# A change to a kernel

A Trainium2 kernel in raw Bass. Each change is traced through the code before it is run; then its result is given, and at the end why.

## The inputs

From the reference program:

~~~python
D_MODEL = 1024
BATCH = 1
SEQ = 512
DEPTH = 1
CTX_LEN = 256
GRID_W = 64
EPS = 1e-6
N_ATTN_HEADS = 8
ATTN_DH = 64
ATTN_DV = 2 * ATTN_DH
ATTN_QK_DIM = N_ATTN_HEADS * 2 * ATTN_DH
ATTN_V_DIM = N_ATTN_HEADS * ATTN_DV
ATTN_SCALE = ATTN_DH ** -0.5
ATTN_QBLOCK = 128
ROPE_THETA = 10000.0
ROPE_AXIS_DIM = ATTN_DH // 2
D_SSD = D_MODEL
SSD_HEADDIM = 64
SSD_HEADS = D_SSD // SSD_HEADDIM
SSD_GROUPS = 4
SSD_HPG = SSD_HEADS // SSD_GROUPS
SSD_STATE = 128
SSD_CONV_W = 3
SSD_CHUNK = 64
XBC_DIM = D_SSD + 2 * SSD_GROUPS * SSD_STATE
IN_SPLITS = (ATTN_QK_DIM, 2 * ATTN_QK_DIM, 2 * ATTN_QK_DIM + ATTN_V_DIM, 2 * ATTN_QK_DIM + ATTN_V_DIM + D_SSD, 2 * ATTN_QK_DIM + ATTN_V_DIM + D_SSD + XBC_DIM, 2 * ATTN_QK_DIM + ATTN_V_DIM + D_SSD + XBC_DIM + 2 * SSD_HEADS)
IN_COLS = IN_SPLITS[-1] + 2 * D_MODEL
N_EXPERTS = 64
EXPERT_FF = 256
SHARED_FF = 256
TOP_K = 8
N_EXPERT_GROUPS = 8
TOPK_GROUPS = 4
ROUTED_SCALE = 2.5
MOE_BLOCK = 128
DEPTH_2 = 2
N_MIXERS = 2
def setup_inputs(seed=0):
    out = dict(first_inputs(seed))
    for name, value in second_inputs(seed + 1).items():
        if name != "x":
            out[name + "_2"] = value
    return out
def setup_inputs(seed=0):
    import zlib
    import numpy as np
    out = dict(_drawn_inputs(seed))
    spreads = {}
    factors = {'lam_k2': 2.834,
     'd_skip': 2.707,
     'attn_norm_2': 2.748,
     'ffn_norm_2': 2.686,
     'a_q_norm_2': 8.0,
     'a_k_norm_2': 8.0,
     'b_gate_bias_f_2': 4.282,
     'b_gate_bias_b_2': 3.745,
     'b_out_norm_2': 6.084}
    for name, (base, spread) in spreads.items():
        noise = np.random.default_rng([zlib.crc32(name.encode()), seed]).standard_normal(out[name].shape)
        drawn = base * np.exp(spread * noise) if base else spread * noise
        out[name] = jnp.asarray(drawn.astype(out[name].dtype))
    for name, factor in factors.items():
        out[name] = (out[name] * factor).astype(out[name].dtype)
    return out
~~~

## The kernel

This version passes the check below. Parts that the changes do not touch are left out, as marked.

~~~python
from contextlib import ExitStack
import concourse.bass as bass
from concourse import mybir
from concourse.alu_op_type import AluOpType as ALU
ACT = mybir.ActivationFunctionType
AX = mybir.AxisListType
F32 = mybir.dt.float32
F32R = mybir.dt.float32r
BF16 = mybir.dt.bfloat16
I32 = mybir.dt.int32
U32 = mybir.dt.uint32
P = 128
D = 1024
KT = D // P
# ... lines 15 to 22 left out
E_N, E_F = 64, 256
MAXBLK = T * 8 // P + E_N
# ... lines 25 to 30 left out
ARENA = 40960
CHW = 2048
CH_ADA = 0
CH_QKV = CH_ADA + 2 * D // 256
CH_MOD = CH_QKV + 12
CH_XBC = CH_MOD + 4 * D // 256
CH_Z = CH_XBC + 8
CH_MERGE = CH_Z + 4
CH_OUT = CH_MERGE + 16
CH_SH = CH_OUT + 4
CH_DIL = CH_SH + 3
CH_DILO = CH_DIL + 36
CH_FF0 = CH_DILO + 4
CH_GLA = CH_FF0 + 33
CH_GLAR = CH_GLA + 8
# ... lines 46 to 52 stand in the diff
def _cols():
    at = 0
    for name, n in [("cc", 16), ("b_ada", 48), ("g_pre_mix", 8), ("g_post_mix", 8), ("g_pre_ffn", 8),
                    ("g_post_ffn", 8), ("g_subln", 1), ("conv_w", 48), ("conv_b", 16), ("d_skip", 8),
                    ("g_ssd", 8), ("attn_norm", 16), ("ffn_norm", 16), ("a_q_norm", 3), ("a_k_norm", 3),
                    ("b_out_norm", 8), ("lam", 256), ("dt_bias", 32), ("a_log", 32), ("router_bias", 64)]:
        VEC[name] = (at, n)
        at += n
    return at
NVEC = _cols()
CONSTS = ["ident", "ones", "rot", "pair", "triu", "tril", "triu_strict", "gtriu", "gtril"]
BLOCK1_SEMS = (
    "mod", "mod_turned", "ada_rows", "ada_turned", "ada_silu", "lam_exp", "lam_dots", "da_bias", "da_diff", "da_exp", "da_head", "da_ln", "da_max", "da_norm", "da_recip", "da_rstd",
    "da_scores", "da_sq", "da_ss", "da_turn", "da_turned", "da_values", "dt_abs", "dt_diff", "dt_ln",
    "dt_raw", "dt_sums", "dta", "qk_cos", "qk_out", "qk_raw", "qk_rot", "qk_sin", "ssd_btok", "ssd_bturn",
# ... lines 68 to 79 left out
def two_blocks(nc, wstream, x_t, ctx_t, vecs, consts, rope_t, gmask_t, dmask_t, iota_t, w_dt, w_router,
               we_gu, we_down, w_z, w_gate_fb, xs, ys, x_saved, out_t, dbg, stop):
    ctx = ExitStack()
    with ctx:
# ... lines 84 to 86 left out
        def sem(name):
            if name in BLOCK2_SEMS:
                name = BLOCK1_SEMS[BLOCK2_SEMS.index(name)]
            if name not in made:
                made[name] = ctx.enter_context(nc.semaphore(name))
            return made[name]
        ring_at = (nc.sbuf_base + 31) // 32 * 32
        ring = sb("ring", [P, NSLOT, CHW])
        ring_r = [nc.alloc_sbuf_tensor_at(f"ring_r{i}", [P, CHW], F32R, offset=ring_at + 4 * CHW * i)
                  for i in range(NSLOT)]
        arena_at = (nc.sbuf_base + 31) // 32 * 32
        arena = sb("arena", [P, ARENA])
        arena_r = [nc.alloc_sbuf_tensor_at(f"arena_r{i}", [P, CHW], F32R, offset=arena_at + 4 * CHW * i)
                   for i in range(ARENA // CHW)]
# ... lines 101 to 106 left out
        wrt = sb("wrt", [P, KT, E_N])
# ... lines 108 to 116 left out
        def view(at, *dims):
# ... lines 118 to 120 left out
            ap = arena[:, at:at + n]
# ... lines 122 to 125 left out
            return ap
        def rounded(at, n):
            assert at % CHW + n <= CHW
            return arena_r[at // CHW][:, at % CHW:at % CHW + n]
        def rounded_rows(at, rows):
            return [rounded(at + T * i, T) for i in range(rows)]
        def split(ap, *dims):
            if len(dims) == 2:
                return ap.rearrange("p (a b) -> p a b", b=dims[1])
            return ap.rearrange("p (a b c) -> p a b c", b=dims[1], c=dims[2])
        def v(name, a=0, n=None):
            at, m = VEC[name]
            return vec[:, at + a:at + a + (m if n is None else n)]
        C = {name: cst[:, i, :] for i, name in enumerate(CONSTS)}
        XT = view(0, KT, T)
# ... lines 141 to 147 stand in the diff
            def __init__(self, eng, name):
                self.eng, self.sem, self.n = eng, sem(name), 0
            def __call__(self, ins):
                ins.then_inc(self.sem, 1)
                self.n += 1
                self.eng.wait_ge(self.sem, self.n)
        def arrived(pe, c):
            pe.wait_ge(sem(f"slot{c % NSLOT}_full"), 16 * (c // NSLOT + 1))
        def wtile(c, k, j, n=P):
            return ring[:, c % NSLOT, k * 256 + j * P:k * 256 + j * P + n]
        def chunk_done(ins):
            ins.then_inc(sem("chunk_done"), 1)
        def load_exp_ln(act):
            act.preload_act_table_set("natural_log_exp_and_others")
        def run_of(c):
            return max(first for first in RUNS if first <= c)
        def whalf(c, part):
            first = run_of(c)
            if first in LO_APART:
                return rounded(WHL + (c - first) % 2 * 2 * CHW + part * CHW, CHW)
            return ring_r[c % NSLOT][:, :] if part else rounded(HI_AT[first][(c - first) % 2], CHW)
        def chunk_hi(act, c):
            arrived(act, c)
            if c - 2 >= run_of(c):
                act.wait_ge(sem("chunk_done"), c - 1)
            act.activation(whalf(c, 0), ring[:, c % NSLOT, :], ACT.Copy).then_inc(sem("chunk_hi"), 1)
        def chunk_lo(pool, c):
            pool.wait_ge(sem("chunk_hi"), SPLIT.index(c) + 1)
            pool.tensor_tensor(whalf(c, 1), ring[:, c % NSLOT, :], whalf(c, 0).bitcast(F32),
                               ALU.subtract).then_inc(sem("chunk_lo"), 1)
        def halves_ready(pe, c):
            pe.wait_ge(sem("chunk_lo"), SPLIT.index(c) + 1)
        def product(pe, out, c, at, rhs, start, stop, n=P):
            hi, lo = (whalf(c, part)[:, at:at + n] for part in range(2))
            pe.matmul(out, hi, rhs[0], start=start, stop=False)
            pe.matmul(out, hi, rhs[1], start=False, stop=False)
            return pe.matmul(out, lo, rhs[0], start=False, stop=stop)
        NLOAD = 9
        def ada_sync(sp):
            for dst, src in ((vec[:, :], vecs), (cst[:, :, :], consts), (XT, x_t), (view(R, KT, TC), ctx_t),
# ... lines 188 to 190 left out
                sp.dma_start(dst, src).then_inc(sem("loaded"), 16)
        def ada_scalar(act):
# ... lines 193 to 196 left out
            act.wait_ge(sem("chunk_done"), CH_ADA + 8)
            act.activation(ADA_OUT, ADA_ROWS, ACT.Copy).then_inc(sem("ada_rows"), 1)
        ADA_ROWS, ADA_OUT = pf[0:2, 0:2 * D], HT.rearrange("p a b -> p (a b)")[0:2, 0:2 * D]
        def ada_tensor(pe):
            pe.wait_ge(sem("ada_silu"), 1)
            for n in range(8):
                c = CH_ADA + n
                arrived(pe, c)
                for k in range(KT):
                    mm = pe.matmul(ADA_ROWS[:, n * 256:n * 256 + 256], cs[:, k, :], wtile(c, k, 0, 256),
                                   start=(k == 0), stop=(k == KT - 1))
                chunk_done(mm)
# ... lines 209 to 213 left out
        def ada_vector(dve):
# ... lines 215 to 222 left out
            link(dve.tensor_tensor(small[:, 4:5], small[:, 3:4], small[:, 2:3], ALU.subtract))
# ... lines 224 to 239 left out
        phases.append(dict(scalar=ada_scalar, tensor=ada_tensor, vector=ada_vector))
# ... lines 241 to 243 left out
        def norm(src, n, dst=None, scale=None, shift=None, residual=None, halves=None):
# ... lines 245 to 251 left out
            def scalar(act):
                load_exp_ln(act)
                for k in range(KT):
                    if k >= 2:
                        act.wait_ge(sem("norm_summed"), 8 * m + k - 1)
                    act.activation(sq[k % 2], src[:, k, :], ACT.Square).then_inc(sem("norm_sq"), 1)
# ... lines 258 to 261 left out
                if halves is not None:
                    for k in range(KT):
                        act.wait_ge(sem("norm_scaled"), 8 * m + k + 1)
                        act.activation(halves[0][k], tmp[k % 2], ACT.Copy).then_inc(sem("norm_out"), 1)
                elif dst is not None:
                    for k in range(KT):
                        act.wait_ge(sem("norm_scaled"), 8 * m + k + 1)
                        if shift is None:
                            act.activation(dst[:, k, :], tmp[k % 2], ACT.Copy).then_inc(sem("norm_out"), 1)
# ... lines 271 to 281 left out
            def vector(dve):
                def low(k):
                    dve.wait_ge(sem("norm_out"), 8 * m + k + 1)
                    dve.tensor_tensor(halves[1][k], tmp[k % 2], halves[0][k].bitcast(F32),
                                      ALU.subtract).then_inc(sem("norm_lo"), 1)
                dve.wait_ge(sem("norm_rstd"), m + 1)
                if halves is not None:
                    for k in range(KT):
# ... lines 290 to 292 left out
                        dve.scalar_tensor_tensor(tmp[k % 2], src[:, k, :], scale(k), rs, ALU.mult,
# ... lines 294 to 297 left out
                for k in range(KT):
                    if dst is not None:
                        if k >= 2:
                            dve.wait_ge(sem("norm_out"), 8 * m + k - 1)
                        if shift is None:
                            dve.scalar_tensor_tensor(tmp[k % 2], src[:, k, :], scale(k), rs, ALU.mult,
                                                     ALU.mult).then_inc(sem("norm_scaled"), 1)
                        else:
                            dve.tensor_tensor(tmp[k % 2], src[:, k, :], rs, ALU.mult).then_inc(sem("norm_scaled"), 1)
                    else:
                        dve.scalar_tensor_tensor(tmp[k % 2], src[:, k, :], scale(k), rs, ALU.mult,
# ... lines 309 to 311 left out
            phases.append(dict(scalar=scalar, tensor=tensor, vector=vector))
        HC = view(R, KT, TC)
        norm(XT, T, HT, lambda k: gain[:, A1 + k:A1 + k + 1], lambda k: mod[:, k, 0:1])
        norm(HC, TC, HC, lambda k: gain[:, A1 + 8 + k:A1 + 9 + k], lambda k: mod[:, k, 1:2])
        O1 = view(R + 2048, H1, T)
# ... lines 317 to 320 left out
        def acc(n):
            return pf[:, (n % 2) * 1536:(n % 2) * 1536 + 1536]
        def qkv_tensor(pe):
# ... lines 324 to 331 left out
            for ch in range(12):
                c = CH_QKV + ch
                a = acc(ch)
                arrived(pe, c)
                if ch >= 2:
                    pe.wait_ge(sem("qk_raw"), ch - 1)
                if ch < 8:
                    for j in range(2):
                        for k in range(KT):
                            mm = pe.matmul(a[:, j * 512:j * 512 + 512], wtile(c, k, j), HT[:, k, :],
                                           start=(k == 0), stop=(k == KT - 1))
                        if ch >= 4:
                            for k in range(KT):
                                mm = pe.matmul(a[:, 1024 + j * 256:1280 + j * 256], wtile(c, k, j), HC[:, k, :],
                                               start=(k == 0), stop=(k == KT - 1))
                else:
                    for t in range(AT):
                        for k in range(KT):
                            lhs = HC[:, k, t * P:t * P + P] if t < 2 else HT[:, k, (t - 2) * P:(t - 1) * P]
                            mm = pe.matmul(a[:, t * 256:t * 256 + 256], lhs, wtile(c, k, 0, 256),
                                           start=(k == 0), stop=(k == KT - 1))
                chunk_done(mm)
                if 1 <= ch < 9:
                    rotate(ch - 1)
        def qkv_scalar(act):
            for ch in range(12):
                a = acc(ch)
                act.wait_ge(sem("chunk_done"), CH_QKV + ch + 1)
                if ch < 8:
# ... lines 361 to 363 left out
                    if ch >= 4:
                        act.activation(K[:, 2 * (ch - 4):2 * (ch - 4) + 2, 0:TC], split(a[:, 1024:1536], 2, 256),
                                       ACT.Copy)
                    act.activation(view(W0 + (ch % 2) * 1024, 1024), a[:, 0:1024], ACT.Copy).then_inc(sem("qk_raw"), 1)
                else:
                    act.activation(V[:, :, (ch - 8) * 256:(ch - 7) * 256], split(a, AT, 256),
                                   ACT.Copy).then_inc(sem("qk_raw"), 1)
# ... lines 371 to 389 left out
        phases.append(dict(tensor=qkv_tensor, scalar=qkv_scalar, gpsimd=qkv_gpsimd, vector=qkv_vector))
# ... lines 391 to 398 left out
        def da_tensor(pe):
# ... lines 400 to 410 left out
            def turn(n):
# ... lines 412 to 415 left out
                if j == 0:
                    arrived(pe, c)
                for k in range(KT):
                    mm = pe.matmul(MOD_ROW, cs[:, k, :], wtile(c, k, j), start=(k == 0), stop=(k == KT - 1))
                if j == 1:
                    chunk_done(mm)
# ... lines 422 to 449 left out
        def da_vector(dve):
# ... lines 451 to 468 left out
            def head(h):
                dve.wait_ge(sem("da_rstd"), h + 1)
                dve.scalar_tensor_tensor(O1[:, h, :], bank(6), small[:, 6:7], view(SQ + 512, 512), ALU.mult,
# ... lines 472 to 481 left out
        def da_scalar(act):
            def turned(n):
# ... lines 484 to 487 left out
                act.activation(MOD_OUT, MOD_ROW, ACT.Copy)
                act.activation(wT(h)[:, :, qt * P:qt * P + P], split(bank(4, TA), AT, P),
                               ACT.Copy).then_inc(sem("da_turned"), 1)
# ... lines 491 to 518 left out
        NFILL = 8
        def fill(pool, buf, i):
            src = rope[:, :, :].rearrange("p a b -> p (a b)").unsqueeze(1).to_broadcast([P, NFILL, D])
            pool.dma_start(buf[i * NFILL * P:(i + 1) * NFILL * P, :].rearrange("(b p) d -> p b d", p=P),
                           src).then_inc(sem("filled"), 16)
        def fill_gpsimd(pool):
            for i in range(MAXBLK // NFILL):
                pool.wait_ge(sem("da_exp"), 4 * i + 1)
                fill(pool, xs, i)
        phases.append(dict(tensor=da_tensor, scalar=da_scalar, vector=da_vector, gpsimd=fill_gpsimd))
        XBC = view(R + 6144, 16, TA)
        Y = view(R + 18432, KT, T)
        SEGS = ((0, TC, 1024), (TC, T, 0))
        def xbc_tensor(pe):
            for t in range(AT):
                for k in range(KT):
                    lhs = HC[:, k, t * P:t * P + P] if t < 2 else HT[:, k, (t - 2) * P:(t - 1) * P]
                    mm = pe.matmul(bank(6, 32, t * 32), lhs, wdt[:, k, :], start=(k == 0), stop=(k == KT - 1))
            mm.then_inc(sem("dt_raw"), 1)
            for ch in range(8):
                c = CH_XBC + ch
                a = acc(ch)
                arrived(pe, c)
                if ch >= 2:
                    pe.wait_ge(sem("xbc_taps"), ch - 1)
                for j in range(2):
                    for k in range(KT):
                        pe.matmul(a[:, j * 512:j * 512 + 512], wtile(c, k, j), HT[:, k, :],
                                  start=(k == 0), stop=(k == KT - 1))
                    for k in range(KT):
                        mm = pe.matmul(a[:, 1024 + j * 256:1280 + j * 256], wtile(c, k, j), HC[:, k, :],
                                       start=(k == 0), stop=(k == KT - 1))
                chunk_done(mm)
        def part(a, j, base, n, lo, hi):
            at = base + j * n
            return a[:, at + lo:at + hi]
        def xbc_scalar(act):
# ... lines 556 to 559 left out
            for ch in range(8):
                act.wait_ge(sem("chunk_done"), CH_XBC + ch + 1)
                for j in range(2):
                    m = 2 * ch + j
                    for first, n, base in SEGS:
                        ins = act.activation(XBC[:, m, first:first + n], part(acc(ch), j, base, n, 0, n), ACT.Identity,
# ... lines 566 to 570 left out
        def xbc_vector(dve):
            link = Link(dve, "xbc_link")
            for ch in range(8):
                dve.wait_ge(sem("xbc_mid"), ch + 1)
                for lo, tap in ((0, 0), (1, 32)):
                    for j in range(2):
                        m = 2 * ch + j
                        for first, n, base in SEGS:
                            o = XBC[:, m, first + 1 - lo:first + n - lo]
                            ins = dve.scalar_tensor_tensor(o, part(acc(ch), j, base, n, lo, n - 1 + lo),
# ... lines 581 to 585 left out
        assert MAXBLK // NFILL == 2 * AT
# ... lines 587 to 594 left out
        def dt_vector(dve):
# ... lines 596 to 602 left out
            for d in range(2):
                ins = dve.scalar_tensor_tensor(DT[:, d], tmp[:, :, 16 * d:16 * d + 16], 0.0,
                                               view(S0 + 576, AT, 32)[:, :, 16 * d:16 * d + 16], ALU.max, ALU.add)
            link(ins)
            for d in range(2):
                ins = dve.scalar_tensor_tensor(
# ... lines 609 to 613 left out
            dve.tensor_tensor(flat(TOEND), bank(7, 192), flat(ACOL), ALU.subtract).then_inc(sem("dt_diff"), 1)
            dve.wait_ge(sem("xbc_silu"), 4)
            for j in range(KT):
                dve.tensor_scalar(Y[:, j, :], XBC[:, j, TC:TA], v("d_skip", j, 1), None, ALU.mult)
# ... lines 618 to 641 left out
        phases.append(dict(tensor=xbc_all_tensor, scalar=xbc_all_scalar, vector=xbc_all_vector))
# ... lines 643 to 698 left out
        def ssd_vector(dve):
# ... lines 700 to 705 left out
            for n, (d, t) in enumerate(STEPS):
                if n < NCTX:
                    xdt(n, d, t)
                if n >= NCTX:
# ... lines 710 to 714 left out
                    for q, hs in enumerate(halves):
                        dve.wait_ge(sem("ssd_rows"), 2 * m + q + 1)
                        dve.wait_ge(sem("ssd_erow"), 2 * m + q + 1)
                        dve.tensor_tensor(DM[:, hs, :], split(bank(4 + 2 * q, 1024), 8, P),
                                          ACOL[:, d, t, hs].unsqueeze(2).to_broadcast([P, 8, P]),
                                          ALU.subtract).then_inc(sem("ssd_sub"), 1)
# ... lines 721 to 731 left out
                    y = Y[:, :, (t - 2) * P:(t - 1) * P]
# ... lines 733 to 741 left out
        def ssd_scalar(act):
            for n, (d, t) in enumerate(STEPS):
# ... lines 744 to 746 left out
                act.activation(BTOK, bank(2), ACT.Copy).then_inc(sem("ssd_btok"), 1)
# ... lines 748 to 781 left out
        phases.append(dict(tensor=ssd_tensor, vector=ssd_vector, scalar=ssd_scalar, gpsimd=ssd_gpsimd))
# ... lines 783 to 785 left out
        def z_tensor(pe):
# ... lines 787 to 793 left out
            for g in range(4):
                c = CH_Z + g
                arrived(pe, c)
                if g >= 2:
                    pe.wait_ge(sem("z_silu"), g - 1)
                for j in range(2):
                    for k in range(KT):
                        mm = pe.matmul(acc(g)[:, j * 512:j * 512 + 512], wtile(c, k, j), HT[:, k, :],
                                       start=(k == 0), stop=(k == KT - 1))
                chunk_done(mm)
# ... lines 804 to 806 left out
        def z_scalar(act):
            def rstd(g):
                act.wait_ge(sem("z_gated"), g + 1)
                act.activation(ZQ[g % 2], Y[:, 2 * g:2 * g + 2, :], ACT.Square).then_inc(sem("z_sq"), 1)
# ... lines 811 to 817 left out
            for g in range(4):
                act.wait_ge(sem("chunk_done"), CH_Z + g + 1)
                if g >= 2:
                    act.wait_ge(sem("z_gated"), g - 1)
                act.activation(ZS[g % 2], split(acc(g)[:, 0:1024], 2, T), ACT.Silu).then_inc(sem("z_silu"), 1)
                if g:
                    rstd(g - 1)
            rstd(3)
        def z_vector(dve):
            for g in range(4):
                y = Y[:, 2 * g:2 * g + 2, :]
                dve.wait_ge(sem("z_silu"), g + 1)
                dve.tensor_tensor(y, y, ZS[g % 2], ALU.mult).then_inc(sem("z_gated"), 1)
                dve.wait_ge(sem("z_rstd"), g + 1)
                for j in range(2):
# ... lines 833 to 887 stand in the diff
                dve.tensor_tensor(dst, acc(1)[:, 0:1024], MG[q % 2], ALU.mult).then_inc(sem("merge_prod"), 1)
# ... lines 889 to 895 stand in the diff
        SHID = view(R + 4096, 2, T)
        WGU = [view(R + 5120 + 4096 * s, KT, 512) for s in range(2)]
        WD = [view(R + 13312 + 2048 * s, 2, D) for s in range(2)]
        XB = [view(R + 17408 + 1024 * s, D) for s in range(2)]
        XBT = [view(R + 19456 + 1024 * s, KT, P) for s in range(2)]
        YO = [view(R + 21504 + 1024 * s, D) for s in range(2)]
        HID = [view(R + 23552 + 256 * s, 256) for s in range(2)]
        HIDT = [view(R + 24064 + 256 * s, 2, P) for s in range(2)]
        SIL = [view(R + 24576 + 256 * s, 256) for s in range(2)]
        M0 = R + 25088
        SCO, SEL, MSK, REP, KEY = (view(M0 + 256 * i, TT, E_N) for i in range(5))
        WTS = view(M0 + 1280, TT, E_N)
        GS8 = view(M0 + 1536, TT, 8, 8)
        GSC = view(M0 + 1792, TT, 8)
        GMK = view(M0 + 1824, TT, 8)
        WSUM = view(M0 + 1856, TT)
        NB = view(M0 + 1860, E_N)
        INCL = view(M0 + 1924, E_N)
        START = view(M0 + 1988, E_N)
# ... lines 915 to 918 left out
        IOTA = view(M0 + 2212, MAXBLK)
        BEF = view(M0 + 2308, MAXBLK)
        BEI = view(M0 + 2404, MAXBLK).bitcast(I32)
        NPF = view(M0 + 2500, 1)
        NPI = view(M0 + 2501, 1).bitcast(I32)
        EVEN = view(M0 + 2502, MAXBLK // 2)
        CMP = view(R + 17408, MAXBLK, E_N)
        PICK = view(R + 17408, 32, E_N)
        CMPG = view(M0 + 2560, TT, 8, 8)
        CMPE = view(M0 + 2816, TT, 8, 8)
        def rt_sync_gpsimd(pool):
            pool.dma_start(view(M0 + 2148, 64 + MAXBLK), iota_t).then_inc(sem("iota_loaded"), 16)
            pool.wait_ge(sem("rt_dest"), 1)
            pool.wait_ge(sem("h2_tok"), 8)
            for t in range(TT):
                for k in range(8):
                    pool.indirect_dma_start(xs, bass.IndirectOffsetOnAxis(ap=DSTI[:, 8 * t + k:8 * t + k + 1], axis=0),
                                            H2TOK[:, t, :], None).then_inc(sem("scattered"), 16)
            pool.wait_ge(sem("scattered"), 16 * 32)
        def rt_tensor(pe):
            for t in range(TT):
                for k in range(KT):
                    mm = pe.matmul(bank(6, E_N, t * E_N), HT[:, k, t * P:t * P + P], wrt[:, k, :],
                                   start=(k == 0), stop=(k == KT - 1))
            mm.then_inc(sem("rt_logits"), 1)
            for c in range(2):
                arrived(pe, CH_SH + c)
                for j in range(2):
                    for k in range(KT):
                        mm = pe.matmul(acc(c)[:, j * 512:j * 512 + 512], wtile(CH_SH + c, k, j), HT[:, k, :],
                                       start=(k == 0), stop=(k == KT - 1))
                chunk_done(mm)
            for q in range(8):
                if q >= 2:
                    pe.wait_ge(sem("h2_tok"), q - 1)
                for i in range(4):
                    mm = pe.transpose(bank(2 + 3 * (q % 2), P, i * P), HT[:, 4 * (q % 2) + i, (q // 2) * P:(q // 2) * P + P],
# ... lines 956 to 958 left out
            for t in range(TT):
                for u in range(t + 1):
                    pe.matmul(bank(7, E_N, t * E_N), C["triu_strict"] if u == t else C["ones"], MSK[:, u, :],
                              start=(u == 0), stop=(u == t))
            for u in range(TT):
                mm = pe.matmul(bank(6, E_N, 256), C["ones"], MSK[:, u, :], start=(u == 0), stop=(u == TT - 1))
            mm.then_inc(sem("rt_pos"), 1)
        def rt_scalar(act):
            act.wait_ge(sem("rt_logits"), 1)
            act.activation(SCO.rearrange("p a b -> p (a b)"), bank(6, 256), ACT.Sigmoid).then_inc(sem("rt_scores"), 1)
            act.wait_ge(sem("chunk_done"), CH_SH + 1)
            act.activation(SHID, split(acc(0)[:, 0:1024], 2, T), ACT.Silu).then_inc(sem("sh_silu"), 1)
            for q in range(8):
                act.wait_ge(sem("h2_turn"), q + 1)
                act.activation(H2TOK[:, q // 2, 512 * (q % 2):512 * (q % 2) + 512], bank(2 + 3 * (q % 2)),
                               ACT.Copy).then_inc(sem("h2_tok"), 1)
        def rt_vector(dve):
# ... lines 976 to 981 left out
            link(dve.tensor_tensor(SEL, SCO, v("router_bias").unsqueeze(1).to_broadcast([P, TT, E_N]), ALU.add))
# ... lines 983 to 1013 left out
            link(dve.tensor_tensor(WTS, WTS, WSUM.unsqueeze(2).to_broadcast([P, TT, E_N]), ALU.mult))
            dve.wait_ge(sem("rt_pos"), 1)
            cnt = bank(6, E_N, 256)
# ... lines 1017 to 1019 left out
            link(dve.tensor_tensor_scan(INCL, C["ones"][:, 0:E_N], NB, 0.0, ALU.mult, ALU.add))
            link(dve.tensor_tensor(START, INCL, NB, ALU.subtract))
            link(dve.tensor_scalar(START, START, 128.0, 1.0, ALU.mult, ALU.add))
            link(dve.tensor_tensor(KEY, split(bank(7, 256), TT, E_N), START.unsqueeze(1).to_broadcast([P, TT, E_N]),
# ... lines 1024 to 1030 left out
            cmp_in = INCL[0:1, :].unsqueeze(1).to_broadcast([1, MAXBLK, E_N])
            link(dve.tensor_tensor(CMP[0:1], cmp_in, IOTA[0:1, :].unsqueeze(2).to_broadcast([1, MAXBLK, E_N]), ALU.is_le))
            link(dve.tensor_reduce(BEF[0:1, :], CMP[0:1], AX.X, ALU.add))
            dve.tensor_scalar(BEI[0:1, :], BEF[0:1, :], float(E_N - 1), None, ALU.min).then_inc(sem("rt_blocks"), 1)
            link(dve.tensor_scalar(EVEN[0:1, :], IOTA[0:1, 0:MAXBLK:2], INCL[0:1, E_N - 1:E_N], None, ALU.is_lt))
            link(dve.tensor_reduce(NPF[0:1, :], EVEN[0:1, :], AX.X, ALU.add))
            dve.tensor_copy(NPI[0:1, :], NPF[0:1, :]).then_inc(sem("rt_blocks"), 1)
            for t in range(TT):
                for k in range(8):
                    dve.scalar_tensor_tensor(PICK[:, 8 * t + k, :], KEY[:, t, :], DST8[:, t, k:k + 1], WTS[:, t, :],
                                             ALU.is_equal, ALU.mult, accum_out=W8[:, t, k:k + 1])
            dve.wait_ge(sem("sh_silu"), 1)
            dve.wait_ge(sem("chunk_done"), CH_SH + 2)
            dve.tensor_tensor(SHID, SHID, split(acc(1)[:, 0:1024], 2, T), ALU.mult)
        phases.append(dict(tensor=rt_tensor, scalar=rt_scalar, vector=rt_vector, gpsimd=rt_sync_gpsimd))
        MOE_STAGE = len(phases)
        def pairs(eng):
            return eng.value_load(NPI[0:1, 0:1], min_val=T * 8 // P // 2, max_val=MAXBLK // 2)
        def moe_sync(sp):
            sp.wait_ge(sem("rt_blocks"), 2)
            sp.wait_ge(sem("stage_ended"), 4 * MOE_STAGE)
# ... lines 1052 to 1063 stand in the diff
            def store(i):
                for s in range(2):
                    sp.wait_ge(sem(f"moe_y{s}"), i + 2)
                    sp.dma_start(ys[bass.ds(i * 256 + s * P, P), :], YO[s]).then_inc(sem(f"moe_out{s}"), 16)
            load(0)
            with sp.Fori(1, n) as i:
                load(i)
                store(i - 1)
            store(n - 1)
            for s in range(2):
                sp.wait_ge(sem(f"moe_out{s}"), n * 16 + 16)
                sp.dma_start(BEF[0:1, s:s + 1], IOTA[0:1, s:s + 1]).then_inc(sem("moe_rows_out"), 16)
        def moe_tensor(pe):
            for name in ("moe_x_used", "moe_gu_used", "moe_d_used"):
                pe.sem_inc(sem(name), 2)
# ... lines 1079 to 1104 left out
        def moe_scalar(act):
            act.sem_inc(sem("moe_y0"), 1)
            act.sem_inc(sem("moe_out0"), 16)
            with act.Fori(0, pairs(act)) as i:
                act.wait_ge(sem("moe_x_used"), i * 2 + 3)
                act.activation(XBT[0].rearrange("p a b -> p (a b)"), pf[:, 0:1024], ACT.Copy).then_inc(sem("moe_xt0"), 1)
# ... lines 1111 to 1114 left out
                act.activation(HIDT[0].rearrange("p a b -> p (a b)"), bank(6, 256), ACT.Copy).then_inc(sem("moe_hidt0"), 1)
                act.wait_ge(sem("moe_d_used"), i * 2 + 3)
                act.wait_ge(sem("moe_out0"), i * 16 + 16)
                act.activation(YO[0], pf[:, 0:1024], ACT.Copy).then_inc(sem("moe_y0"), 1)
# ... lines 1119 to 1134 left out
        phases.append(dict(tensor=moe_tensor, scalar=moe_scalar, vector=moe_vector, gpsimd=moe_gpsimd))
        GB = [view(R + 5120 + 1024 * i, D) for i in range(8)]
        F = view(R + 13312, KT, T)
        def gather_gpsimd(pool):
            for n in range(32):
                if n >= 8:
                    pool.wait_ge(sem("g_used"), n - 7)
                pool.indirect_dma_start(GB[n % 8], None, ys, bass.IndirectOffsetOnAxis(ap=DSTI[:, n:n + 1], axis=0)
# ... lines 1143 to 1153 left out
        def gather_tensor(pe):
            c = CH_SH + 2
            arrived(pe, c)
# ... lines 1157 to 1161 left out
            for j in range(KT):
# ... lines 1163 to 1165 left out
                if j == KT - 1:
                    chunk_done(mm)
        def gather_scalar(act):
            act.wait_ge(sem("chunk_done"), CH_SH + 3)
            for j in range(KT):
                act.activation(F[:, j, :], bank(j), ACT.Copy)
        phases.append(dict(tensor=gather_tensor, scalar=gather_scalar, vector=gather_vector, gpsimd=gather_gpsimd))
        norm(F, T, None, lambda k: gain[:, G2 + k:G2 + k + 1], residual=XT)
        BLOCK1_STAGES = len(phases)
# ... lines 1175 to 1181 left out
        DH = (rounded_rows(R + 22528, KT), rounded_rows(4096, KT))
# ... lines 1183 to 1193 left out
        phases[-1]["gpsimd"] = dil_load_gpsimd
# ... lines 1195 to 1213 left out
        def dil_tensor(pe):
            def project(h, aside=None):
                hq, g, s, j = dil_half(h)
                c = CH_DIL + h // 2
# ... lines 1218 to 1225 left out
                if j == 0:
                    halves_ready(pe, c)
# ... lines 1228 to 1230 left out
                if s < 2:
                    for k in range(KT):
                        between(k)
                        mm = product(pe, out, c, k * 256 + j * P, (DH[0][k], DH[1][k]), k == 0, k == KT - 1)
                else:
                    for x in range(2 * KT):
# ... lines 1237 to 1240 left out
                        hi, lo = (half[k][:, tokens] for half in DH)
                        whi, wlo = (whalf(c, part)[:, k * 256:k * 256 + 256] for part in range(2))
                        o = out[:, (t % 2) * 256:(t % 2) * 256 + 256]
                        pe.matmul(o, hi, whi, start=(k == 0), stop=False)
                        pe.matmul(o, hi, wlo, start=False, stop=False)
# ... lines 1246 to 1248 left out
                else:
                    chunk_done(mm)
# ... lines 1251 to 1307 left out
        def dil_scalar(act):
            def evacuate(h):
# ... lines 1310 to 1315 left out
                else:
                    act.wait_ge(sem("chunk_done"), CH_DIL + h // 2 + 1)
                    if h // 2 + 2 < 36:
                        chunk_hi(act, CH_DIL + h // 2 + 2)
                if n is None:
                    act.activation(dv(hq, g)[:, 2 * j:2 * j + 2, :].rearrange("p a b -> p (a b)"), bank(5 + h % 2),
                                   ACT.Copy).then_inc(sem("dil_evac"), 1)
                else:
# ... lines 1324 to 1326 left out
                    act.activation(DRAW, bank(5 + h % 2), ACT.Copy)
# ... lines 1328 to 1335 left out
            def turned(u):
# ... lines 1337 to 1339 left out
                act.activation(DPT[score_pair(u)].rearrange("p a b -> p (a b)"), bank(2, TA),
                               ACT.Copy).then_inc(sem("dil_turned"), 1)
# ... lines 1342 to 1348 left out
            chunk_hi(act, CH_DIL)
            chunk_hi(act, CH_DIL + 1)
# ... lines 1351 to 1364 left out
        def dil_gpsimd(pool):
            chunk_lo(pool, CH_DIL)
            chunk_lo(pool, CH_DIL + 1)
            for h in range(4 * NH):
# ... lines 1369 to 1374 left out
                if h % 2 == 1 and h // 2 + 2 < 36:
                    chunk_lo(pool, CH_DIL + h // 2 + 2)
            pool.wait_ge(sem("chunk_done"), CH_DIL + 36)
# ... lines 1378 to 1430 left out
        phases.append(dict(tensor=dil_tensor, scalar=dil_scalar, vector=dil_vector, gpsimd=dil_gpsimd))
        def project_out(name, base, src):
            def tensor(pe):
                for n in range(4):
                    arrived(pe, base + n)
                    if n >= 2:
                        pe.wait_ge(sem(name), n - 1)
                    for j in range(2):
                        for k in range(KT):
                            mm = pe.matmul(acc(n)[:, j * 512:j * 512 + 512], wtile(base + n, k, j), src[:, k, :],
                                           start=(k == 0), stop=(k == KT - 1))
                    chunk_done(mm)
            def vector(dve):
                for n in range(4):
                    x = XT[:, 2 * n:2 * n + 2, :]
                    dve.wait_ge(sem("chunk_done"), base + n + 1)
                    dve.tensor_tensor(x, x, split(acc(n)[:, 0:1024], 2, T), ALU.add).then_inc(sem(name), 1)
            phases.append(dict(tensor=tensor, vector=vector))
        project_out("dil_proj", CH_DILO, OD)
        HHL = (rounded_rows(R + 20480, KT), rounded_rows(R + 24576, KT))
        FHL = (rounded_rows(R + 8192, FF_PARTS[0]), rounded_rows(R + 8192 + FF_PARTS[0] * T, FF_PARTS[0]))
        FS = [view(R + 28672 + 512 * i, T) for i in range(2)]
        FV = [view(R + 29696 + 512 * i, T) for i in range(2)]
        def swiglu(f, base):
# ... lines 1455 to 1459 left out
            def tensor(pe):
                for part, (first, tiles, t0) in enumerate(parts):
                    for n in range(tiles):
                        c = first + n
                        halves_ready(pe, c)
# ... lines 1465 to 1468 left out
                        for j in range(2):
                            for k in range(KT):
                                mm = product(pe, acc(n)[:, j * 512:j * 512 + 512], c, k * 256 + j * P,
                                             (HHL[0][k], HHL[1][k]), k == 0, k == KT - 1)
                        chunk_done(mm)
                    for b in range(tiles * KT):
                        o, k = divmod(b, tiles)
                        c = first + tiles + b // 16
                        if b % 16 == 0:
                            halves_ready(pe, c)
# ... lines 1479 to 1482 left out
                        mm = product(pe, down(o), c, (b % 16) * P, (FHL[0][k], FHL[1][k]),
                                     k == 0, k == tiles - 1)
                        if b % 16 == 15:
                            chunk_done(mm)
            def scalar(act):
                chunk_hi(act, base)
                chunk_hi(act, base + 1)
                for first, tiles, t0 in parts:
                    for n in range(tiles):
                        c = first + n
                        act.wait_ge(sem("chunk_done"), c + 1)
                        if t0 + n >= 2:
                            act.wait_ge(S("value"), t0 + n - 1)
                        act.activation(FS[n % 2], acc(n)[:, 0:512], ACT.Silu).then_inc(S("silu"), 1)
                        chunk_hi(act, c + 2)
                        act.wait_ge(S("value"), t0 + n + 1)
                        act.activation(FHL[0][n], FV[n % 2], ACT.Copy).then_inc(S("hid_hi"), 1)
                    for c in range(first + tiles, first + tiles * 3 // 2):
                        if c + 2 < base + 33:
                            chunk_hi(act, c + 2)
            def gpsimd(pool):
                for c in range(base, base + 33):
                    chunk_lo(pool, c)
            def vector(dve):
                for part, (first, tiles, t0) in enumerate(parts):
                    def low(n):
                        dve.wait_ge(S("hid_hi"), t0 + n + 1)
                        dve.tensor_tensor(FHL[1][n], FV[n % 2], FHL[0][n].bitcast(F32),
                                          ALU.subtract).then_inc(S("hid_lo"), 1)
                    for n in range(tiles):
# ... lines 1513 to 1515 left out
                        dve.tensor_tensor(FV[n % 2], acc(n)[:, 512:1024], FS[n % 2], ALU.mult).then_inc(S("value"), 1)
# ... lines 1517 to 1519 left out
                    for o in range(KT):
                        dve.wait_ge(sem("chunk_done"), first + tiles + (tiles * o + tiles - 1) // 16 + 1)
# ... lines 1522 to 1524 left out
            phases.append(dict(tensor=tensor, scalar=scalar, vector=vector, gpsimd=gpsimd))
        norm(XT, T, None, lambda k: v("ffn_norm", k, 1), halves=HHL)
        swiglu(0, CH_FF0)
        norm(XT, T, HT, lambda k: v("attn_norm", 8 + k, 1))
# ... lines 1529 to 1541 left out
        phases[-1]["gpsimd"] = lin_load_gpsimd
        def lin_tensor(pe):
            for d in range(2):
                for k in range(KT):
                    mm = pe.matmul(pf[32 * d:32 * d + 16, 3072:3584], wdt[:, k, 16 * d:16 * d + 16], HT[:, k, :],
# ... lines 1547 to 1555 left out
            for n in range(8):
                c = CH_GLA + n
                arrived(pe, c)
                if n >= 2:
                    pe.wait_ge(sem("lin_evac"), n - 1)
                if n < 4:
                    for j in range(2):
                        for k in range(KT):
                            mm = pe.matmul(acc2(n)[:, j * 512:j * 512 + 512], wtile(c, k, j), HT[:, k, :],
                                           start=(k == 0), stop=(k == KT - 1))
                else:
                    for t in range(TT):
                        for k in range(KT):
                            mm = pe.matmul(acc2(n)[:, t * 256:t * 256 + 256], HT[:, k, t * P:t * P + P],
                                           wtile(c, k, 0, 256), start=(k == 0), stop=(k == KT - 1))
                chunk_done(mm)
        def lin_scalar(act):
            act.wait_ge(sem("lin_z"), 1)
            for d in range(2):
                ins = act.activation(ZT[32 * d:32 * d + 16, :], pf[32 * d:32 * d + 16, 3072:3584], ACT.Copy)
            ins.then_inc(sem("lin_zt"), 1)
            for i in range(8):
                act.wait_ge(sem("lin_gate"), i + 1)
                act.activation(LA[:, i // TT, i % TT, :], bank(6 + i % 2), ACT.Copy).then_inc(sem("lin_raw"), 1)
# ... lines 1580 to 1583 left out
            for n in range(8):
                act.wait_ge(sem("chunk_done"), CH_GLA + n + 1)
                if n < 4:
                    dst = (LQ, LK)[n // 2][:, 2 * (n % 2):2 * (n % 2) + 2, :]
                    act.activation(dst, split(acc2(n), 2, T), ACT.Copy).then_inc(sem("lin_evac"), 1)
                else:
                    act.activation(LV[:, :, (n - 4) * 256:(n - 3) * 256], split(acc2(n), TT, 256),
                                   ACT.Copy).then_inc(sem("lin_evac"), 1)
        def lin_vector(dve):
# ... lines 1593 to 1596 left out
            dve.scalar_tensor_tensor(la, la, 0.0, LTMP, ALU.min, ALU.subtract)
        phases.append(dict(tensor=lin_tensor, scalar=lin_scalar, vector=lin_vector))
# ... lines 1599 to 1610 left out
        def gla_tensor(pe):
            for h in range(GH):
# ... lines 1613 to 1643 left out
                for e in range(2):
                    for c in range(NC):
# ... lines 1646 to 1648 left out
                        for d in range(2):
                            steps.append((LV[rows, c // 2, h * 256 + e * P:h * 256 + e * P + P], AM[d][rows, c // 2, :]))
# ... lines 1651 to 1655 left out
        def gla_vector(dve):
# ... lines 1657 to 1661 left out
            for h in range(GH):
                for d in range(2):
# ... lines 1664 to 1670 left out
                    dve.tensor_tensor(split(KEL[d], NC, GC), BLS[:, d, :].unsqueeze(2).to_broadcast([P, NC, GC]),
                                      split(bank(d), NC, GC), ALU.subtract).then_inc(sem("gla_diff"), 1)
# ... lines 1673 to 1689 left out
        def gla_scalar(act):
            for h in range(GH):
# ... lines 1692 to 1700 left out
                for d in range(2):
                    i = 2 * h + d
                    act.wait_ge(sem("gla_kturn"), i + 1)
                    act.activation(KET[d].rearrange("p a b -> p (a b)"), bank(4 + d), ACT.Copy).then_inc(sem("gla_kturned"), 1)
                act.wait_ge(sem("gla_omm"), h + 1)
                for odd in range(2):
                    dst = OG[:, 2 * h:2 * h + 2, :].rearrange("p a (c o t) -> p a c o t", o=2, t=GC)[:, :, :, odd, :]
                    src = split(pf[:, 1024 * odd:1024 * odd + 1024], 2, 512)[:, :, 0:T // 2]
# ... lines 1709 to 1718 left out
        phases.append(dict(tensor=gla_tensor, scalar=gla_scalar, vector=gla_vector, gpsimd=gla_gpsimd))
# ... lines 1720 to 1739 left out
        def lgate_scalar(act):
            for g in range(GH):
# ... lines 1742 to 1745 left out
                act.wait_ge(sem("chunk_done"), CH_GLAR + g + 1)
                act.activation(LS[g % 2], split(acc(g)[:, 0:1024], 2, T), ACT.Silu).then_inc(sem("lg_silu"), 1)
# ... lines 1748 to 1752 left out
        def lgate_vector(dve):
            link = Link(dve, "lg_link")
            for g in range(GH):
                y = OG[:, 2 * g:2 * g + 2, :]
                dve.wait_ge(sem("lg_rstd"), g + 1)
                for j in range(2):
                    ins = dve.scalar_tensor_tensor(y[:, j, :], y[:, j, :], v("b_out_norm", 2 * g + j, 1), LR[g % 2],
# ... lines 1760 to 1763 left out
        phases.append(dict(tensor=lgate_tensor, scalar=lgate_scalar, vector=lgate_vector))
# ... lines 1765 to 1783 left out
        def _(sp):
            ada_sync(sp)
            for c in range(CH_END if stop is None else LIMIT):
# ... lines 1787 to 1789 left out
                if last in SPLIT and run_of(last) in LO_APART:
                    sp.wait_ge(sem("chunk_lo"), SPLIT.index(last) + 1)
                elif last >= 0:
                    sp.wait_ge(sem("chunk_done"), last + 1)
                sp.dma_start(ring[:, c % NSLOT, :], wstream[c]).then_inc(sem(f"slot{c % NSLOT}_full"), 16)
            if stop is None:
                sp.wait_ge(sem("stage_ended"), 4 * len(phases))
                sp.dma_start(out_t, XT).then_inc(sem("out"), 16)
                sp.wait_ge(sem("out"), 16)
            else:
                sp.wait_ge(sem("stage_ended"), 4 * len(phases[:stop]))
                sp.dma_start(dbg, arena[:, :]).then_inc(sem("out"), 16)
                sp.dma_start(out_t, arena[:, 0:4096].rearrange("p (k t) -> p k t", t=T)).then_inc(sem("out"), 16)
                sp.wait_ge(sem("out"), 32)
# ... lines 1804 to 1925 left out
~~~

## The check

Each version is built for the chip and then run in the instruction-level simulator with its race detector on. The run must end, and the outputs must be finite and agree with the reference within bounds. A version can fail by a data race, a semaphore race, a deadlock, NaN or inf, wrong values, a read of memory that it has not written, or a refusal by the build. The simulator fills memory that was never written with NaN and refuses most reads of bytes that still belong to an earlier tile.

## Change 1, to the kernel above

~~~diff
--- before.py
+++ after.py
@@ -46,7 +46,7 @@
 CH_GLAO = CH_GLAR + 4
 CH_FF1 = CH_GLAO + 4
 CH_END = CH_FF1 + 33
-RUNS = {CH_DIL: 36, CH_FF0: 33, CH_FF1: 33}
+RUNS = {CH_MERGE: 20, CH_DIL: 36, CH_FF0: 33, CH_FF1: 33}
 SPLIT = [c for first, n in RUNS.items() for c in range(first, first + n)]
 LO_APART = (CH_FF0, CH_FF1)
 VEC = {}
@@ -141,7 +141,7 @@
         HT = view(4096, KT, T)
         R = 8192
         WHL = R
-        HI_AT = {CH_DIL: (0, CHW)}
+        HI_AT = {CH_MERGE: (R, R + 30720), CH_DIL: (0, CHW)}
         A1, A2, G1, G2 = 0, 16, 24, 32
         phases = []
         class Link:
@@ -833,55 +833,81 @@
                     ins = dve.scalar_tensor_tensor(y[:, j, :], y[:, j, :], v("g_ssd", 2 * g + j, 1), ZR[g % 2],
                                                    ALU.mult, ALU.mult)
                 ins.then_inc(sem("z_out"), 1)
-        def fill_end_gpsimd(pool):
-            pool.wait_ge(sem("filled"), 16 * 2 * (MAXBLK // NFILL))
         phases.append(dict(tensor=z_tensor, scalar=z_scalar, vector=z_vector))
         MERGED = view(R + 6144, KT, T)
         MG = [view(R + 10240 + 1024 * i, 1024) for i in range(2)]
         MT = view(R + 12288, 1024)
         MIX = view(R + 13312, KT, T)
+        SOURCES = (HT, O1, Y, MERGED)
+        HALVES = [(rounded_rows(hi, KT), rounded_rows(at, KT)) for hi, at in
+                  ((R + 22528, 4096), (R + 26624, R + 2048), (R + 13312, R + 18432), (R + 22528, R + 6144))]
+        def source_hi(act, x, k):
+            act.activation(HALVES[x][0][k], SOURCES[x][:, k, :], ACT.Copy).then_inc(sem("source_hi"), 1)
+        def source_lo(dve, x, k):
+            dve.wait_ge(sem("source_hi"), 8 * x + k + 1)
+            dve.tensor_tensor(HALVES[x][1][k], SOURCES[x][:, k, :], HALVES[x][0][k].bitcast(F32),
+                              ALU.subtract).then_inc(sem("source_lo"), 1)
         def merge_tensor(pe):
+            def products(n, x, fresh):
+                c = CH_MERGE + n
+                halves_ready(pe, c)
+                for j in range(2):
+                    for k in range(KT):
+                        if fresh and j == 0:
+                            pe.wait_ge(sem("source_lo"), 8 * x + k + 1)
+                        mm = product(pe, acc(n)[:, j * 512:j * 512 + 512], c, k * 256 + j * P,
+                                     (HALVES[x][0][k], HALVES[x][1][k]), k == 0, k == KT - 1)
+                chunk_done(mm)
             for n in range(16):
-                c = CH_MERGE + n
-                src = (HT, O1, HT, Y)[n % 4]
-                arrived(pe, c)
                 if n >= 2 and n % 2 == 0:
                     pe.wait_ge(sem("merge_gate"), n // 2)
                 if n >= 2 and n % 2 == 1:
                     pe.wait_ge(sem("merge_prod"), n // 2)
-                for j in range(2):
-                    for k in range(KT):
-                        mm = pe.matmul(acc(n)[:, j * 512:j * 512 + 512], wtile(c, k, j), src[:, k, :],
-                                       start=(k == 0), stop=(k == KT - 1))
-                chunk_done(mm)
+                products(n, (0, 1, 0, 2)[n % 4], n in (0, 1, 3))
             for n in range(4):
-                c = CH_OUT + n
-                arrived(pe, c)
-                if n == 0:
-                    pe.wait_ge(sem("merge_sum"), 4)
                 if n < 2:
                     pe.wait_ge(sem("merge_gate"), 8)
                     pe.wait_ge(sem("merge_prod"), 8)
                 else:
                     pe.wait_ge(sem("mix_out"), n - 1)
-                for j in range(2):
-                    for k in range(KT):
-                        mm = pe.matmul(acc(n)[:, j * 512:j * 512 + 512], wtile(c, k, j), MERGED[:, k, :],
-                                       start=(k == 0), stop=(k == KT - 1))
-                chunk_done(mm)
+                products(16 + n, 3, n == 0)
         def merge_scalar(act):
+            chunk_hi(act, CH_MERGE)
+            for k in range(KT):
+                source_hi(act, 0, k)
+            chunk_hi(act, CH_MERGE + 1)
+            for x in (1, 2):
+                for k in range(KT):
+                    source_hi(act, x, k)
             for q in range(8):
-                act.wait_ge(sem("chunk_done"), CH_MERGE + 2 * q + 1)
+                c = CH_MERGE + 2 * q
+                act.wait_ge(sem("chunk_done"), c + 1)
                 if q >= 2:
                     act.wait_ge(sem("merge_prod"), q - 1)
                 act.activation(MG[q % 2], acc(0)[:, 0:1024], ACT.Sigmoid).then_inc(sem("merge_gate"), 1)
+                chunk_hi(act, c + 2)
+                if q == 7:
+                    for k in range(6):
+                        source_hi(act, 3, k)
+                chunk_hi(act, c + 3)
+            act.wait_ge(sem("merge_sum"), 4)
+            for k in (6, 7):
+                source_hi(act, 3, k)
             for n in range(4):
                 act.wait_ge(sem("chunk_done"), CH_OUT + n + 1)
+                if n < 2:
+                    chunk_hi(act, CH_OUT + n + 2)
                 act.activation(MIX[:, 2 * n:2 * n + 2, :], split(acc(n)[:, 0:1024], 2, T),
                                ACT.Copy).then_inc(sem("mix_out"), 1)
         def merge_vector(dve):
+            for x in range(3):
+                for k in range(KT):
+                    source_lo(dve, x, k)
             for q in range(8):
                 m = MERGED[:, 2 * (q // 2):2 * (q // 2) + 2, :].rearrange("p a b -> p (a b)")
+                if q == 7:
+                    for k in range(6):
+                        source_lo(dve, 3, k)
                 dve.wait_ge(sem("chunk_done"), CH_MERGE + 2 * q + 2)
                 dve.wait_ge(sem("merge_gate"), q + 1)
                 dst = m if q % 2 == 0 else MT
@@ -889,7 +915,13 @@
                 if q % 2 == 1:
                     dve.wait_ge(sem("merge_prod"), q + 1)
                     dve.tensor_tensor(m, m, MT, ALU.add).then_inc(sem("merge_sum"), 1)
-        phases.append(dict(tensor=merge_tensor, scalar=merge_scalar, vector=merge_vector, gpsimd=fill_end_gpsimd))
+            for k in (6, 7):
+                source_lo(dve, 3, k)
+        def merge_gpsimd(pool):
+            for c in range(CH_MERGE, CH_MERGE + 20):
+                chunk_lo(pool, c)
+            pool.wait_ge(sem("filled"), 16 * 2 * (MAXBLK // NFILL))
+        phases.append(dict(tensor=merge_tensor, scalar=merge_scalar, vector=merge_vector, gpsimd=merge_gpsimd))
         norm(MIX, T, None, lambda k: gain[:, G1 + k:G1 + k + 1], residual=XT)
         norm(XT, T, HT, lambda k: gain[:, A2 + k:A2 + k + 1], lambda k: mod[:, 24 + k, 0:1])
         H2TOK = view(R, TT, D)
@@ -1052,12 +1084,15 @@
             n = pairs(sp)
             def load(i):
                 for s in range(2):
-                    e = sp.value_load(BEI[0:1, bass.ds(i * 2 + s, 1)], min_val=0, max_val=E_N - 1)
                     sp.wait_ge(sem("moe_x_used"), i * 2 + (s + 1))
                     sp.dma_start(XB[s], xs[bass.ds(i * 256 + s * P, P), :]).then_inc(sem(f"moe_x{s}"), 16)
+                for s in range(2):
+                    e = sp.value_load(BEI[0:1, bass.ds(i * 2 + s, 1)], min_val=0, max_val=E_N - 1)
                     sp.wait_ge(sem("moe_gu_used"), i * 2 + (s + 1))
                     sp.dma_start(WGU[s].rearrange("p a b -> p (a b)"),
                                  we_gu[bass.ds(e, 1)].rearrange("o p n -> (o p) n")).then_inc(sem(f"moe_wgu{s}"), 16)
+                for s in range(2):
+                    e = sp.value_load(BEI[0:1, bass.ds(i * 2 + s, 1)], min_val=0, max_val=E_N - 1)
                     sp.wait_ge(sem("moe_d_used"), i * 2 + (s + 1))
                     sp.dma_start(WD[s].rearrange("p a b -> p (a b)"),
                                  we_down[bass.ds(e, 1)].rearrange("o p n -> (o p) n")).then_inc(sem(f"moe_wd{s}"), 16)
~~~

### Trace

1. Hunks in order.
 - `RUNS` gains `CH_MERGE: 20`, so `SPLIT` starts with 20 new chunks and later indices shift by 20.
 - `HI_AT` gains (R, R+30720) for the merge chunks.
 - The merge phase gains `HALVES`, semaphores `source_hi` and `source_lo`, split products on PE, chunk and source rounding on ACT, source remainders on DVE, and chunk remainders on Pool with the `filled` wait moved there.
 - `load` in `moe_sync` now issues both X loads, then both WGU, then both WD.

2. `RUNS`. CH_OUT = CH_MERGE+16 with 4 chunks, so 20 covers merge and out exactly. `chunk_hi`/`chunk_lo` counts use `SPLIT.index(c) + 1`, so DIL's first chunk now waits for 21. The merge phase increments each 20 times: ACT rounds chunks 0 and 1, then 2..17 in pairs for q=0..7, then 18 and 19 for n=0,1; Pool loops over 20. In the printed lines the totals agree. `LO_APART` is unchanged, so SP reloads a merge slot after `chunk_done`, which PE gives after reading the low half in `ring_r`. That closes the slot.

3. Space and alignment, in words with R=8192. High chunks: 8192..10240 (old HC) and 38912..40960, both whole 2048 pieces, ending exactly at ARENA.
 - x0: high 30720..34816, low over HT 4096..8192.
 - x1: high 34816..38912, low over O1 10240..14336.
 - x2: high 21504..25600 (MIX's place), low over Y 26624..30720.
 - x3: high 30720..34816 again, low over MERGED 14336..18432.
 MG is 18432..20480 and MT 20480..21504. The 512-word rows never cross a 2048 boundary (21504 % 2048 = 1024, rows at 1024 and 1536), so the assertion in `rounded` holds. Nothing live overlaps except by reuse, taken below. The z-phase buffer addresses and the phase barrier are in lines left out.

4. Operands. ACT writes F32R copies; DVE subtracts SBUF from SBUF; Pool touches only ring and arena, never PSUM. All start at partition 0. The lows are written in place, element for element. `source_hi` and `source_lo` fall through `sem()` to a new semaphore unless listed in `BLOCK2_SEMS`. The kernel already recycles names, and the Trainium skill gives 256 semaphores on the core, of which some are reserved; the total cannot be formed from the printed lines.

5. First trips. ACT: chunk 0 high, x0 k=0..7, chunk 1 high, x1, x2. `source_hi` reaches 24. DVE waits 8x+k+1 for each and raises `source_lo` to 24. PE n=0 waits 1..8, n=1 waits 9..16, n=3 waits 17..24; n=2 reuses x0. DVE overwrites the source only after ACT has read it, and PE reads the high only after DVE, hence after ACT. This ordering holds.

6. Deadlock, middle trip q=3, c=6: ACT waits chunk 6 done and `merge_prod` 2, raises `merge_gate` 4, rounds chunk 8 (needs chunk 6 done), then chunk 9 (needs chunk 7 done). PE n=7 needs `merge_prod` 3, from DVE q=2, which needs chunk 5 and `merge_gate` 3. All earlier. It advances.

7. Last trip, q=7, c=14: ACT waits chunk 14, `merge_prod` 6, raises `merge_gate` 8, rounds chunk 16, then runs x3 k=0..5, then chunk 17, which waits for chunk 15. PE n=15 needs `merge_prod` 7 (DVE q=6) and chunk 15's halves, rounded at q=6. DVE at q=7 waits for `source_hi` 25..30, given before ACT blocks. Then `merge_sum` 4 releases k=6,7; chunks 18 and 19 follow chunks 16 and 17. No cycle.

8. Reuse of x0's high at 30720 by x3: its last reader is n=14 (14 % 4 = 2, x=0). ACT has waited for `chunk_done` CH_MERGE+15, which covers n=14. Safe. MIX over x2's high: the last reader is n=15, before the out chunks on PE; the Trainium skill's tensor engine page says matmuls complete in program order. Safe.

9. Does ACT's read of MERGED rows 0..5 at q=7 follow their writes? Rows 4 and 5 are written at q=4 (product into `m`) and again at q=5 by `dve.tensor_tensor(m, m, MT, ALU.add).then_inc(sem("merge_sum"), 1)`. That sum is issued after `dve.wait_ge(sem("merge_prod"), q + 1)`, that is after `merge_prod` reached 6; its own signal is `merge_sum` 3. Before `source_hi(act, 3, k)` ACT has waited for `merge_prod` q-1 = 6. That value is reached by the product of q=5, before the sum starts. So this wait does not cover the sum.

10. Does some other path cover it?
 - `chunk_done` CH_MERGE+15 comes from PE n=14. PE by then has waited `merge_prod` 6 (n=13), `merge_gate` 7 (ACT q=6) and `source_lo` 24.
 - `merge_prod` 7, which DVE raises after the sum in its queue, is waited for only by PE n=15, not yet required here.
 - `chunk_hi(act, c + 2)` with c+2 = 16 asks for `chunk_done` CH_MERGE+15, the same value; Pool waits on `chunk_hi` alone.
 - Chunk 16's arrival depends on SP and a recycled slot; with a ring of two or more slots, that is chunk 14 or earlier.
 - The only ACT wait on `merge_sum` asks for 4 and stands after the loop.
 Nothing orders the q=5 sum before ACT reads rows 4 and 5. In time the sum probably finishes during chunks 13 and 14, so values may well be right, but the accesses are unordered.

11. Rows 0..3: the sums of q=1 and q=3 precede the q=5 product in DVE's FIFO, so `merge_prod` 6 covers them. On DVE itself, `source_lo(dve, 3, 4)` reads rows its own q=5 sum wrote, again with no `merge_sum` wait; the q=6 product stands between them. Rows 6,7 are closed by `act.wait_ge(sem("merge_sum"), 4)`.

12. `filled`: Pool's wait moved after the chunk loop, still inside the phase and before the scatter. Closed.

13. MoE `load`. At i=0 all waits are 1 and 2, met by `sem_inc(..., 2)`. At i=1 they are 3 and 4, met by consuming pair 0, already fully loaded. Waiting for X slot 1 before WGU slot 0 asks only for pair 0 work. `store(i-1)` still follows. `e` is reloaded from BEI for WD, same index. Each slot keeps its semaphore. No fault.

14. Weighing: counts, space, reuse and progress close. The remaining finding is ACT's early rounding of MERGED rows 4 and 5, whose last writer signals `merge_sum` 3 that no one awaits. The race detector should report an unordered DVE write and ACT read. The doubt is whether it judges by order or by overlap in simulated time. The forecast is a data race.

Verdict before the run: it fails with a data race (chance of passing: 21 in 100).

### Result

The version failed with a data race.

~~~text
RaceCondition: Single-core race (core 0)
READ(arena) without proper synchronization with prior op WRITE(arena) which is DVE instruction #532, but this READ is only synchronized with DVE instructions through #531.
Prior Instruction I-16654 : DVE TensorTensor wait:S[merge_prod]>=6 out=[dt.float32@arena_set+16384:[[40960, 128], [1, 1024]]] in=[dt.float32@arena_set+16384:[[40960, 128], [1, 1024]], dt.float32@arena_set+20480:[[40960, 128], [1, 1024]]] op=AluOpType.add  update:S[merge_sum]++1
Current Instruction I-13690 : ACT Activation out=[dt.float32r@arena_r16_69_set:[[2048, 128], [1, 512]]] in=[dt.float32@arena_set+16384:[[40960, 128], [1, 512]], 0, 1, 0] func=ActivationFunctionType.Copy  update:S[source_hi]++1
~~~

## Trying a fix

Steps 9 and 10 found it: DVE instruction #532 is the q=5 sum, waiting for `merge_prod` 6 and raising `merge_sum` to 3. Offset 16384 is 14336+2048, row 4 of MERGED, read by ACT's `source_hi(act, 3, 4)`. ACT needs `merge_sum` 3 first.

~~~diff
--- before.py
+++ after.py
@@ -888,4 +888,5 @@
                 chunk_hi(act, c + 2)
                 if q == 7:
+                    act.wait_ge(sem("merge_sum"), 3)
                     for k in range(6):
                         source_hi(act, 3, k)
~~~

The wait puts the sums of rows 0 to 5 before ACT's copies, and through `source_hi` before DVE's remainders. It adds no cycle: the third sum needs only `merge_prod` 6, which ACT has already awaited. The fourth sum stands behind `source_hi` 25 to 30 on DVE, so its increment follows this wait. No buffer or semaphore is added. The remaining risk is a second fault in left-out lines, chiefly scratch addresses or the accuracy of the result; a pass is likely. Chance of passing: 87 in 100.

The patched version passed the check.

The run confirms that the printed order now satisfies the detector and that the check finds no second fault; the patched version was not run on a chip. The wait cures the fault. Rows 0 to 3 were already covered, so their copies wait for slightly more than they need; a wait placed before k=4 would spare them. The change is otherwise kept whole, but no run tested its MoE `load` hunk alone.

## Why change 1 failed

The deciding rule comes from the message: a read must be synchronized with the prior write. The skill's overview page likewise says that engines synchronize only through semaphores. Before the change ACT did not read MERGED in this phase: PE read it, behind `pe.wait_ge(sem("merge_sum"), 4)`.

On a chip the order is equally absent. PE must finish n=13 and n=14 before ACT gets there, so the sum would likely have landed, and harm is unclear (not run).

The trace in hindsight. The trace's forecast was right, and steps 9 and 10 decided it. The result settles step 14's doubt: the detector reported the missing order. Step 10's "probably finishes" is a guess about time, not run. Step 3's reuse of z-phase buffers and step 10's ring size rest on left-out lines. Step 11's DVE read of row 4, "again with no `merge_sum` wait", is covered in the patched version: `source_lo` waits for `source_hi`, which ACT now gives only after `merge_sum` 3.

To carry over. When a change makes another engine read a buffer earlier, find the last instruction that writes each row and check that the reader waits, directly or through a chain of waits, for that one's increment or for one that is ordered after it; a semaphore raised by an earlier step of the same computation, here the product before the sum, does not cover it.
